# A change to a kernel

A Trainium2 kernel in Tile. Each change is traced through the code before it is run; then its result is given, and at the end why.

## The inputs

From the reference program:

~~~python
D_MODEL = 1024
BATCH = 1
SEQ = 256
DEPTH = 1
HG_HEADS = 8
HG_DK = 128
HG_DV = 128
HG_WIDTH = HG_HEADS * HG_DK
HG_VWIDTH = HG_HEADS * HG_DV
HG_CHUNK = 64
NORM_EPS = 1e-5
RW_HEAD = 64
RW_HEADS = D_MODEL // RW_HEAD
RW_WIDTH = RW_HEADS * RW_HEAD
DECAY_LORA = 64
AAA_LORA = 64
MV_LORA = 32
GATE_LORA = 128
RW_LN_EPS = 64e-5
RW_SPLITS = (RW_WIDTH, RW_WIDTH, RW_WIDTH, DECAY_LORA, DECAY_LORA, AAA_LORA, GATE_LORA)
RW_COLS = 3 * RW_WIDTH + 2 * DECAY_LORA + AAA_LORA + GATE_LORA
IN_SPLITS = (HG_WIDTH, HG_WIDTH, HG_WIDTH, HG_VWIDTH, HG_VWIDTH, RW_COLS, D_MODEL, D_MODEL)
IN_COLS = 3 * HG_WIDTH + 2 * HG_VWIDTH + RW_COLS + 2 * D_MODEL
N_EXPERTS = 32
TOP_K = 4
D_EXPERT = D_MODEL
SWIGLU_ALPHA = 1.702
SWIGLU_LIMIT = 7.0
MOE_BLOCK = 256
DN_ALPHA = (2 * DEPTH) ** 0.25
DN_BETA = (8 * DEPTH) ** -0.25
kernel_name = 'hgrn2_rwkv7_gated_moe_deepnorm_encoder'
~~~

The reference program's inputs, by name, type and shape:

~~~text
x: float32 [1, 256, 1024]
w_in: float32 [1, 1024, 10560]
hg_lb_logits: float32 [1, 1024]
hg_norm_w: float32 [1, 128]
rw_mu: float32 [1, 3392]
rw_w0: float32 [1, 2, 1024]
rw_w_up: float32 [1, 2, 64, 1024]
rw_a0: float32 [1, 1024]
rw_a_up: float32 [1, 64, 1024]
rw_g_up: float32 [1, 128, 1024]
rw_k_k: float32 [1, 1024]
rw_k_a: float32 [1, 1024]
rw_r_k: float32 [1, 16, 64]
rw_lnx_w: float32 [1, 1024]
rw_lnx_b: float32 [1, 1024]
rw_v_down: float32 [0, 1024, 32]
rw_v_up: float32 [0, 32, 1024]
rw_v0: float32 [0, 1024]
proj_a: float32 [1, 1024, 1024]
proj_b: float32 [1, 1024, 1024]
w_out: float32 [1, 1024, 1024]
ln1_g: float32 [1, 1024]
ln1_b: float32 [1, 1024]
router_w: float32 [1, 1024, 32]
router_b: float32 [1, 32]
moe_w1: float32 [1, 32, 1024, 2048]
moe_b1: float32 [1, 32, 2048]
moe_w2: float32 [1, 32, 1024, 1024]
moe_b2: float32 [1, 32, 1024]
ln2_g: float32 [1, 1024]
ln2_b: float32 [1, 1024]
~~~

## The kernel

This version passes the check below. Parts that the changes do not touch are left out, as marked.

~~~python
import math
from contextlib import ExitStack
import concourse.bass as bass
import concourse.tile as tile
from concourse import mybir
from concourse._compat import with_exitstack
F32 = mybir.dt.float32
F32R = mybir.dt.float32r
BF16 = mybir.dt.bfloat16
I32 = mybir.dt.int32
AF = mybir.ActivationFunctionType
OP = mybir.AluOpType
PSUM = bass.MemoryType.PSUM
P = 128
S = 256
D = 1024
KT = 8
KAPPA = math.exp(-0.5)
ALPHA = 2.0 ** 0.25
NE = 32
C_HQ, C_FF, C_FB, C_HI, C_OG = 0, 1024, 2048, 3072, 4096
C_RW = 5120
C_LORA = C_RW + 3072
C_GA, C_GB = 8512, 9536
STEPS = 8
QUARTER = 90.0
NW = 3
RB = 3
LA = 3
NG = 4
def rb(h):
    return 64 * (1 - h)
def qb(h, d):
    return rb(h) + (32 if d == 0 else 0)
def qk(h, d):
    return rb(h) + (0 if d == 0 else 32)
@with_exitstack
def tile_encoder(ctx: ExitStack, tc: tile.TileContext, A, out):
    nc = tc.nc
    V, SC, G, T = nc.vector, nc.scalar, nc.gpsimd, nc.tensor
    const = ctx.enter_context(tc.tile_pool(name="const", bufs=1))
    jp = const.tile([P, P], I32, name="jp")
    G.iota(jp, pattern=[[1, P]], base=0, channel_multiplier=-1)
    ident = const.tile([P, P], F32, name="ident")
    V.tensor_scalar(ident, jp, 0.0, None, op0=OP.is_equal)
    tri = const.tile([P, P], F32, name="tri")
    V.tensor_scalar(tri, jp, 0.0, None, op0=OP.is_gt)
    ones = const.tile([P, P], F32, name="ones")
    V.memset(ones, 1.0)
    w_in = A["w_in"][0]
    def rsqrt(pool, src, n, scale, eps, floor=False):
        s = pool.tile([P, n], F32, name="nw_s")
        if floor:
            V.tensor_scalar(s, src, eps, None, op0=OP.max)
        else:
            V.tensor_scalar(s, src, scale, eps, op0=OP.mult, op1=OP.add)
        y = pool.tile([P, n], F32, name="nw_y")
        t = pool.tile([P, n], F32, name="nw_t")
        V.tensor_scalar(y.bitcast(I32), s.bitcast(I32), 1, None, op0=OP.logical_shift_right)
# ... lines 60 to 66 left out
    ps = front.enter_context(tc.tile_pool(name="ps", bufs=3, space=PSUM))
    fc = front.enter_context(tc.tile_pool(name="fc", bufs=1))
    def bank(tag, bufs=None):
        return ps.tile([P, 512], F32, name="bank_" + tag, tag=tag, bufs=bufs)
    bd, bs, bc, bh, by = (lambda t=t, n=n: bank(t, n) for t, n in (("d", 3), ("p", 1), ("c", 2), ("h", 1), ("y", 1)))
    def cp(eng, out, in_):
        if eng is SC:
            SC.activation(out, in_, AF.Copy)
        else:
            eng.tensor_copy(out, in_)
    late = ctx.enter_context(tc.tile_pool(name="late", bufs=1, side="right"))
    X = late.tile([P, KT, S], F32, name="xT0", tag="r", bufs=4)
    obT = late.tile([P, KT, S], F32, name="obT", tag="r", bufs=4)
    oaT = late.tile([P, KT, S], F32, name="oaT", tag="r", bufs=4)
    ring = front.enter_context(tc.tile_pool(name="ring", bufs=3))
    def split(hi, lo, src, eng):
        SC.activation(hi, src, AF.Copy)
        eng.tensor_tensor(out=lo, in0=src, in1=hi.bitcast(F32), op=OP.subtract)
    hlp = [None]
    recent = [None]
    def run_all(gen):
        try:
            while True:
                next(gen)
        except StopIteration as s:
            return s.value
    def dense(*args, **kw):
        return run_all(dense_parts(*args, **kw))
    def dense_parts(w, c0, mov, tok=False, tiles=(0, 1)):
# ... lines 96 to 98 left out
        for kh in range(2):
            wt = ring.tile([P, 4, 256], F32, name="wt")
            recent[0] = nc.sync.dma_start(out=wt, in_=w[512 * kh:512 * kh + 512, c0:c0 + 256].rearrange("(k p) n -> p k n", p=P))
            for kq in range(2):
                wq = wt[:, 2 * kq:2 * kq + 2, :]
                if pair:
                    wh = hlp[0].tile([P, 2, 256], F32R, name="wh")
                    wl = hlp[0].tile([P, 2, 256], F32R, name="wl")
# ... lines 107 to 121 left out
    ld = tc.alloc_tile_pool(name="ld", bufs=1)
    x_tok = ld.tile([P, 2, D], F32, name="x_tok")
# ... lines 124 to 126 left out
    prm = ld.tile([P, P], F32, name="prm")
# ... lines 128 to 145 left out
    for k in range(0, KT, 2):
        b = bd()
        for kk in range(2):
            for t in range(2):
                T.transpose(out=b[:, kk * 256 + t * P:kk * 256 + (t + 1) * P],
                            in_=x_tok[:, t, (k + kk) * P:(k + kk + 1) * P], identity=ident)
        cp((V, SC)[k // 2 % 2], X[:, k:k + 2, :], b.rearrange("p (k s) -> p k s", k=2))
    nrow = n
    b = bs()
    T.transpose(out=b[:, :nrow], in_=prm[:nrow, :], identity=ident[:nrow, :nrow])
    pv = fc.tile([P, nrow], F32, name="pv")
    V.tensor_copy(pv, b[:, :nrow])
    hm = fc.tile([P, nrow], F32, name="hm")
    V.tensor_scalar(hm, pv, 0.5, None, op0=OP.mult)
    om = fc.tile([P, nrow], F32, name="om")
# ... lines 161 to 163 left out
    id64 = fc.tile([P, 64], F32, name="id64")
    V.tensor_tensor(out=id64, in0=ident[:, 0:64], in1=ident[:, 64:128], op=OP.add)
    blk = fc.tile([P, P], F32, name="blk")
    V.memset(blk, 0.0)
    V.memset(blk[0:64, 0:64], 1.0)
    V.memset(blk[64:128, 64:128], 1.0)
    jm = ld.tile([P, 32], F32, name="jm")
# ... lines 171 to 173 left out
    smask = fc.tile([P, 2, 64], F32, name="smask")
# ... lines 175 to 178 left out
    umask = fc.tile([P, 4], I32, name="umask")
# ... lines 180 to 183 left out
    half = fc.tile([P, 2], F32, name="half")
    m16 = fc.tile([P, 32], F32, name="m16")
    V.memset(m16, 0.0)
    pi = fc.tile([P, 1], I32, name="pi")
    G.iota(pi, pattern=[[0, 1]], base=0, channel_multiplier=1)
    V.tensor_scalar(pi, pi, 16, None, op0=OP.bitwise_and)
# ... lines 190 to 195 left out
    reset = fc.tile([P, S], F32, name="reset")
    V.memset(reset, 1.0)
    V.memset(reset[:, 0:S:32], 0.0)
    ii = ld.tile([P, 2, 32], I32, name="ii")
    G.iota(ii[:, 0, :], pattern=[[0, 32]], base=0, channel_multiplier=1)
    G.iota(ii[:, 1, :], pattern=[[1, 32]], base=0, channel_multiplier=0)
    xo = ld.tile([P, 32], I32, name="xo")
    V.tensor_tensor(out=xo, in0=ii[:, 0, :], in1=ii[:, 1, :], op=OP.bitwise_xor)
    V.tensor_scalar(xo, xo, 31, None, op0=OP.bitwise_and)
    lmask = fc.tile([P, 6, 32], I32, name="lmask")
    V.tensor_scalar(lmask[:, 0, :], xo, 0, None, op0=OP.is_equal)
    xs = ld.tile([P, 32], I32, name="xs")
    for l in range(5):
        V.tensor_scalar(xs, xo, l, None, op0=OP.logical_shift_right)
        V.tensor_scalar(lmask[:, l + 1, :], xs, 1, None, op0=OP.is_equal)
    gb1 = late.tile([P, 16], F32, name="gb1")
    V.tensor_copy(gb1, pv[:, row["g1"]:row["g1"] + 16])
    rwt = late.tile([P, KT, NE], F32, name="rwt")
    nc.scalar.dma_start(out=rwt, in_=A["router_w"][0].rearrange("(k p) e -> p k e", p=P))
    rbt = late.tile([P, NE], F32, name="rbt")
    rsrc = A["router_b"][0]
    nc.scalar.dma_start(out=rbt, in_=bass.AP(tensor=rsrc.tensor, offset=rsrc.offset, ap=[[0, P], [1, NE]]))
    def col(t, name, j=0):
        return t[:, row[name] + j:row[name] + j + 1]
    hl = pv[:, row["hl"]:row["hl"] + 8]
    sm = fc.tile([P, 4, 8], F32, name="sm")
    V.tensor_tensor(out=sm[:, 0], in0=hl, in1=hl, op=OP.subtract)
    SC.activation(sm[:, 1], sm[:, 0], AF.Exp)
    V.reciprocal(sm[:, 0], sm[:, 1])
    V.tensor_tensor(out=sm[:, 2], in0=sm[:, 0], in1=sm[:, 1], op=OP.mult)
    lbt = fc.tile([P, 2, 8], F32, name="lbt")
    V.tensor_tensor(out=lbt[:, 0], in0=sm[:, 2], in1=sm[:, 2], op=OP.subtract)
    V.tensor_scalar(lbt[:, 1], lbt[:, 0], -0.5, 0.5, op0=OP.mult, op1=OP.add)
    V.tensor_tensor(out=lbt[:, 0], in0=lbt[:, 0], in1=lbt[:, 1], op=OP.add)
    ld.release()
    bias = late.tile([P, 4, 768], BF16, name="bias")
    sel = late.tile([P, 32], BF16, name="sel")
    V.tensor_tensor(out=sel, in0=ident[:, 0:32], in1=ident[:, 64:96], op=OP.add)
    V.tensor_tensor(out=sel, in0=sel, in1=ident[:, 96:128], op=OP.add)
    def split_biases(tmp, g):
        bg = bias[:, g]
        fg = tmp.tile([P, 2, STEPS, 2, 32], F32, name="BK").rearrange("p d i s t -> p (d i s t)")[:, :768]
        for c0, src in ((0, A["moe_b1"][0]), (512, A["moe_b2"][0])):
            n = src.shape[1] // 4
            with tc.issue_after(recent[0].ins):
                nc.scalar.dma_start(out=fg[:, c0:c0 + n], in_=bass.AP(tensor=src.tensor, offset=src.offset + 32 * g * n,
                                                                      ap=[[0, 4], [n, 32], [1, n]]))
        SC.activation(bg, fg, AF.Copy)
        V.tensor_tensor(out=fg, in0=fg, in1=bg, op=OP.subtract)
        SC.activation(bg[64:128], fg[64:128], AF.Copy)
        V.tensor_tensor(out=bg[96:128], in0=fg[96:128], in1=bg[96:128], op=OP.subtract)
    sh = front.enter_context(tc.tile_pool(name="sh", bufs=1))
    pads = [fc.tile([P, S + 2], F32, name=f"pad{i}") for i in range(2)]
# ... lines 249 to 251 left out
    def shift(dst, src, name, j=0, n=P):
        pad = pads[npad[0] % 2]
        npad[0] += 1
        cp(SC, pad[:n, 1:S + 1], src)
        t1 = sh.tile([P, S], F32, name="sh_t")
        SC.activation(t1[:n], src, AF.Copy, scale=col(om, name, j)[:n])
        s = sh.tile([P, S], F32, name="sh_s")
        V.tensor_tensor(out=s[:n], in0=pad[:n, 0:S], in1=pad[:n, 2:S + 2], op=OP.add)
        V.scalar_tensor_tensor(out=dst, in0=s[:n], scalar=col(hm, name, j)[:n], in1=t1[:n],
                               op0=OP.mult, op1=OP.add)
    def sigmoid(dst, src, bias=None):
        SC.activation(dst, src, AF.Tanh, scale=0.5, **({} if bias is None else dict(bias=bias)))
        V.tensor_scalar(dst, dst, 0.5, 0.5, op0=OP.mult, op1=OP.add)
    lora = fc.tile([P, 3, S], F32, name="lora")
    b = lora1
    shift(lora[:, 0, :], b[:, :S], "muw")
    shift(lora[:64, 1, :], b[:64, S:], "mua", n=64)
    SC.activation(lora[:, 0, :], lora[:, 0, :], AF.Tanh)
    b = lora2
    shift(lora[:, 2, :], b[:, S:], "mug")
    sigmoid(lora[:, 2, :], lora[:, 2, :])
    done = set()
    box = {}
    def dense_stream(rw, tmp, hp):
# ... lines 276 to 284 left out
        for t_ in ("A", "B"):
            g = late.tile([P, 2, 512], F32, name="gate2", tag=t_)
# ... lines 287 to 289 left out
        for n, t_ in enumerate(("kt", "k0", "sq", "sg")):
            yield from gate_part(C_GA + 256 * n, [tmp.tile([P, 512], F32, name="gate", tag=t_)])
            split_biases(tmp, n)
        done.add("gates")
    def prepare_stream(rw, tmp):
        for c in range(4):
            yield ("at", c * QUARTER + 15)
            yield ("need", f"run{c - 2}")
            yield ("need", f"k{c}")
            yield from rwkv_prepare(c, rw, tmp)
    def mix_stream(hp):
        for c in range(4):
            yield ("at", c * QUARTER + 50)
            yield ("need", f"in{c}")
            yield from hgrn_mix(c, hp)
            done.add(f"mix{c}")
        hp.release()
        pools["s"] = ctx.enter_context(tc.tile_pool(name="ringS", bufs=1, side="right")), 2
        done.add("ring")
    def run_stream(rw, W):
        for c in range(4):
            yield ("at", c * QUARTER + 70)
            yield ("need", f"inv{c}")
            yield from rwkv_run(c, rw, W)
            done.add(f"run{c}")
# ... lines 315 to 337 left out
    def rwkv_columns(qi, rw, tmp):
        kt = tmp.tile([P, 2, S], F32, name="kt")
        AS = late.tile([P, 2, 2, S], F32, name="AS", tag="A")
        vT = rw.tile([P, 2, S], F32, name="vT")
        box[f"col{qi}"] = kt, AS, vT
        def column(i, dst):
            b = yield from dense_parts(w_in, C_RW + 1024 * i + 256 * qi, X)
            for r in range(2):
                shift(dst[:, r], b[:, r * S:(r + 1) * S], "mu", 8 * i + 2 * qi + r)
            done.add("krv"[(1, 0, 2).index(i)] + str(qi))
        for i in (1, 0, 2):
            yield from column(i, (AS[:, :, 1], kt, vT)[i])
    def rwkv_prepare(qi, rw, tmp):
        kt, AS, vT = box[f"col{qi}"]
        L = [late.tile([P, 2, 16, 64], F32, name="L", tag="l", bufs=4) for _ in range(2)]
        Y = rw.tile([P, 16, 32], F32, name="Y", bufs=2)
        bon = rw.tile([P, 2, S], F32, name="bon", bufs=2)
        BS = rw.tile([P, 2, STEPS - 1, 2, 64], F32, name="BS", bufs=2)
        scl = rw.tile([P, 2, 2, STEPS - 1], F32, name="scl", bufs=2)
        vt = rw.tile([P, 2, 2, P], F32, name="vt", bufs=2)
        box[f"prep{qi}"] = L, Y, vt, bon, BS, scl
        cq = slice(256 * qi, 256 * qi + 256)
        wup = tmp.tile([P, 256], F32, name="wup")
        nc.scalar.dma_start(out=wup, in_=A["rw_w_up"][0].rearrange("a l n -> (a l) n")[:, cq])
        aup = tmp.tile([64, 256], F32, name="aup")
        nc.scalar.dma_start(out=aup, in_=A["rw_a_up"][0][:, cq])
        KB = late.tile([P, 2, 2, S], F32, name="KB", tag="B")
        k0 = tmp.tile([P, 2, S], F32, name="k0")
        sq = tmp.tile([P, 2, S], F32, name="sq")
# ... lines 367 to 378 left out
        for r in range(2):
            for t in range(2):
                for h in range(2):
                    n = 4 * r + 2 * t + h
                    T.matmul(b[64 * h:64 * h + 64, r * S + t * P:r * S + (t + 1) * P],
                             lhsT=rs[:, n:n + 1].to_broadcast([P, 64]), rhs=ident, start=True, stop=True)
        V.tensor_tensor(out=AS[:, :, 0], in0=k0, in1=b.rearrange("p (r s) -> p r s", r=2), op=OP.mult)
        sqb = tmp.tile([P, 2, S], F32, name="sqb", tag="sq")
# ... lines 387 to 389 left out
        for t in range(2):
            for r in range(2):
                T.transpose(out=b[:, (2 * t + r) * P:(2 * t + r + 1) * P], in_=vT[:, r, t * P:(t + 1) * P], identity=ident)
        cp(V, vt.rearrange("p t r c -> p (t r c)"), b)
        yield 1
        def pair(r):
# ... lines 396 to 398 left out
            sg = tmp.tile([P, 2, S], F32, name="sg", tag="sg")
            b = bs()
            for d in range(2):
                T.matmul(b[:, d * S:(d + 1) * S], lhsT=wup[64 * d:64 * d + 64, cj],
                         rhs=lora[64 * d:64 * d + 64, 0, :], start=True, stop=True)
                SC.activation(sg[:, d, :], b[:, d * S:(d + 1) * S], AF.Tanh, scale=0.5,
                              bias=col(hm, "w0", 8 * d + j))
            V.tensor_scalar(sg, sg, 0.5, 0.5, op0=OP.mult, op1=OP.add)
            at = tmp.tile([P, S], F32, name="at")
            b = bs()
            T.matmul(b[:, :S], lhsT=aup[:, cj], rhs=lora[:64, 1, :], start=True, stop=True)
            sigmoid(at, b[:, :S], col(hm, "a0", j))
            yield 1
# ... lines 412 to 422 left out
            ee = late.tile([P, 2048], F32, name="ee", tag="e")
# ... lines 424 to 427 left out
            E = ee[:, 0:1024].rearrange("p (a s) -> p a s", a=4)
            csv = cs.rearrange("p (c t) -> p c t", t=32)
            V.scalar_tensor_tensor(out=E[:, 1:3, :].rearrange("p d (c t) -> p (d c) t", t=32),
                                   in0=csv[:, :, 31:32].to_broadcast([P, 16, 32]), scalar=-0.5, in1=csv,
                                   op0=OP.mult, op1=OP.add)
            V.tensor_tensor(out=E[:, 0:4:3, :], in0=E[:, 1:3, :], in1=sg, op=OP.subtract)
            yield 2
            hc = tmp.tile([P, 2, 7], F32, name="hc")
# ... lines 436 to 438 left out
            sc_ = scl[:, r]
            SC.activation(sc_, hc, AF.Exp, scale=-0.5 * KAPPA)
            EXB = ee[:, 1024:1536].rearrange("p (a s) -> p a s", a=2)
            SC.activation(EXB[:, 0], E[:, 1], AF.Exp, scale=KAPPA)
            SC.activation(EXB[:, 1], E[:, 3], AF.Exp, scale=-KAPPA)
            SC.activation(E[:, 0:2], E[:, 0:2], AF.Exp, scale=-KAPPA)
            SC.activation(E[:, 2:4], E[:, 2:4], AF.Exp, scale=KAPPA)
            yield 2
            BK = tmp.tile([P, 2, STEPS, 2, 32], F32, name="BK")
# ... lines 448 to 481 left out
        def inverse():
            ee = late.tile([P, 2048], F32, name="ee", tag="e")
            Q = ee[:, 0:512].rearrange("p (n t) -> p n t", n=16)
            N = tmp.tile([P, 16, 16], F32, name="N", tag="k0")
            R = tmp.tile([P, 64], F32, name="R")
            RS = tmp.tile([P, 16, 32], F32, name="RS", tag="sg")
            def blocks(ap, q, d):
                v = ap.rearrange("p n (u t) -> p t u n", u=2)
                return v if d == 0 else v[:, ::-1, ::-1, :]
# ... lines 491 to 512 left out
            XB = ee[:, 512:1024].rearrange("p (n t) -> p n t", n=16)
# ... lines 514 to 540 left out
    def rwkv_run(qi, rw, W):
        L, Y, vt, bon, BS, scl = box[f"prep{qi}"]
        gup = rw.tile([P, 256], F32, name="gup")
# ... lines 544 to 549 left out
        def values(i):
            for d in range(2):
                c = 7 - i if d else i
                for h in range(2):
                    cp(SC, W[qk(h, d):qk(h, d) + 32, i % NW, :, 2 * h + d, :],
                       vt[32 * (c % 4):32 * (c % 4) + 32, c // 4, :, 64 * h:64 * h + 64])
        def outputs(i):
            for r in range(2):
                for h in range(2):
                    for d in range(2):
                        c = 7 - i if d else i
                        T.matmul(yv[32 * (c % 4):32 * (c % 4) + 32, c // 4, r, h, :], lhsT=L[h][:, d, 8 * r + i, 32:64],
                                 rhs=W[:, i % NW, r, 2 * h + d, :], start=c % 4 not in begun, stop=i >= 6 and r + h == 2)
                        begun.add(c % 4)
        def step_operand(i):
            Zi = rw.tile([P, 2, 2, 2, 64], F32, name="Z", bufs=3)
            b = bc()
            bv = b[:, :256].rearrange("p (r c) -> p r c", r=2)
            for r in range(2):
                T.transpose(out=bv[:, r, :], in_=BS[:, r, i].rearrange("p d t -> p (d t)"), identity=ident)
            for h in range(2):
                hs = slice(64 * h, 64 * h + 64)
                for r in range(2):
                    if r:
                        for d in range(2):
                            SC.activation(Zi[hs, r, h, d], id64[hs], AF.Copy, scale=scl[hs, r, d, i:i + 1])
                    else:
                        G.tensor_tensor(out=Zi[hs, r, h], in0=id64[hs].unsqueeze(1).to_broadcast([64, 2, 64]),
# ... lines 578 to 581 left out
        def chain():
# ... lines 583 to 588 left out
            for i in range(STEPS):
# ... lines 590 to 593 left out
                yield 0.7
                g_ps = bc()
                for r in range(2):
                    for h in range(2):
# ... lines 598 to 601 left out
                g = rw.tile([P, 2, 64], F32, name="gs")
                cp(V, g, g_ps[:, 0:128].rearrange("p (r v) -> p r v", r=2))
                yield 0.7
                u_ps = bc()
                for r in range(2):
                    for h in range(2):
# ... lines 608 to 615 left out
                if i == STEPS - 1:
                    outputs(i)
                    break
                b = bc()
                s_ps = b[:, 0:256].rearrange("p (r d v) -> p r d v", r=2, d=2)
                for r in range(2):
# ... lines 622 to 630 left out
        def finish():
            st = rw.tile([P, 8, 6], F32, name="gn_st")
            mv = rw.tile([P, 8, 2], F32, name="gn_mv")
# ... lines 634 to 636 left out
            for n in range(8):
                V.bn_aggr(mv[:, n, :], st[:, n, :])
            yield 1
            rs = rsqrt(rw, mv[:, :, 1], 8, 1.0, 64e-5)
            yn = rw.tile([P, 4, P], F32, name="yn", tag="Z", bufs=3)
            ynv = yn.rearrange("p a (h v) -> p (a h) v", h=2)
            for n in range(8):
                V.tensor_scalar(ynv[:, n, :], yg[:, n, :], mv[:, n, 0:1], rs[:, n:n + 1],
                                op0=OP.subtract, op1=OP.mult)
            yield 2
            b = bc()
            for r in range(2):
                for t in range(2):
                    T.transpose(out=b[:, r * S + t * P:r * S + (t + 1) * P], in_=yn[:, 2 * t + r, :], identity=ident)
            b2 = bc()
            for r in range(2):
                j = 2 * qi + r
                T.matmul(b2[:, r * S:(r + 1) * S], lhsT=gup[:, r * P:(r + 1) * P], rhs=lora[:, 2, :],
                         start=True, stop=True)
                V.scalar_tensor_tensor(out=bon[:, r], in0=b[:, r * S:(r + 1) * S], scalar=col(pv, "lw", j),
# ... lines 657 to 662 left out
    def hgrn_in(g, hp):
        N2 = 2 * S
        q = hp.tile([P, N2], F32, name="hq", tag="hq")
        FT = hp.tile([P, 2, N2], F32, name="FT")
        b = yield from dense_parts(w_in, C_HQ + 256 * g, X)
        cp(V, q, b)
        for d, c in ((1, C_FF), (0, C_FB)):
            b = yield from dense_parts(w_in, c + 256 * g, X)
            SC.activation(FT[:, d], b, AF.Tanh, scale=0.5)
            for hh in range(2):
                f = FT[:, d, hh * S:(hh + 1) * S]
                jj = 2 * g + hh
                SC.activation(f, f, AF.Identity, scale=lbt[:, 1, jj:jj + 1], bias=lbt[:, 0, jj:jj + 1])
        done.add(f"f{g}")
        vt = hp.tile([P, 2, 256], F32, name="hv")
        og = hp.tile([P, N2], F32, name="og")
# ... lines 679 to 682 left out
        b = yield from dense_parts(w_in, C_OG + 256 * g, X)
        SC.activation(og, b, AF.Tanh, scale=0.5)
        V.scalar_tensor_tensor(out=og, in0=og, scalar=1.0, in1=b, op0=OP.add, op1=OP.mult)
        done.add(f"og{g}")
    def hgrn_mix(g, hp):
        N2 = 2 * S
        q, FT, vt, og = box[f"in{g}"]
        QQ = hp.tile([P, 2, N2], F32, name="QQ")
        KK = hp.tile([P, 2, N2], F32, name="KK")
        V.tensor_tensor(out=QQ, in0=FT, in1=q.unsqueeze(1).to_broadcast([P, 2, N2]), op=OP.mult)
        V.tensor_scalar(KK[:, ::-1, :], FT, -1.0, 1.0, op0=OP.mult, op1=OP.add)
        As = hp.tile([P, 4, 32], F32, name="As")
        Am = hp.tile([P, 2, 2, S], F32, name="Am")
        def pick(tt, h):
            base = tt[:, 0, :]
            return bass.AP(tensor=base.tensor, offset=base.offset,
                           ap=[base.ap[0], [2 * h, N2 // (2 * h)], [N2 + h, 2], [1, h]])
        def tpick(tt, nb, h, off, st):
            base = tt[:, 0, :]
            return bass.AP(tensor=base.tensor, offset=base.offset + off,
                           ap=[base.ap[0], [2, N2 // (2 * h)], [st, 2], [0, h]])
        def sub(ap, tok, n, h):
            nb = max(1, n // (2 * h))
            b0 = tok // (2 * h)
            return ap[:, b0:b0 + nb]
        b = bh()
        bv = b[:, :128].rearrange("p (a t) -> p a t", a=4)
# ... lines 710 to 717 left out
        yield 1
        nb = N2
        for l in range(8):
            h = 1 << l
            qa, ka = pick(QQ, h), pick(KK, h)
            if l < 5:
                KS = hp.tile([P, N2], F32, name="KS", tag="hq")
# ... lines 725 to 754 left out
            elif l == 6:
                b = bh()
                bv = b[:, :256].rearrange("p (a s t) -> p a s t", a=2, s=2)
                for hh in range(2):
                    for sh_ in range(2):
                        for sd in range(2):
                            s0 = hh * S + P * sh_ + 64 * sd
                            t0 = hh * S + P * sh_ + 64 * (1 - sd)
                            T.matmul(bv[64 * sd:64 * sd + 64, hh, sh_, :], lhsT=KK[:, sd, s0:s0 + 64],
                                     rhs=QQ[:, 1 - sd, t0:t0 + 64], start=True, stop=True)
                for sd in range(2):
                    r0 = slice(64 * sd, 64 * sd + 64)
                    for sh_ in range(2):
                        c0 = P * sh_ + 64 * (1 - sd)
                        cp(V, Am[r0, sh_, :, c0:c0 + 64], bv[r0, :, sh_, :])
            else:
# ... lines 771 to 779 left out
            if l < 7:
                st = (FT[:, 1, 0:1].offset - FT[:, 0, 0:1].offset)
                (V, V, G)[l % 3].tensor_tensor(out=qa, in0=qa, in1=tpick(FT, nb, h, 1, st - 1), op=OP.mult)
                V.tensor_tensor(out=ka, in0=ka, in1=tpick(FT, nb, h, st + 1, -st - 1), op=OP.mult)
                if l < 6:
                    nb //= 2
                    (V, G)[l % 2].tensor_tensor(out=FT[:, :, :nb], in0=FT[:, :, 0:2 * nb:2], in1=FT[:, :, 1:2 * nb:2],
                                    op=OP.mult)
            yield 2.5
        yield ("need", f"og{g}")
        b = bh()
        ov = b.rearrange("p (a c) -> p a c", c=P)
        for hh in range(2):
            for tt in range(2):
                for t in range(2):
                    T.matmul(ov[:, 2 * hh + tt, :], lhsT=Am[:, t, hh, tt * P:(tt + 1) * P],
                             rhs=vt[:, t, hh * P:(hh + 1) * P], start=t == 0, stop=t == 1)
        ms = hp.tile([P, 4], F32, name="hms")
        on = hp.tile([P, 4, P], F32, name="hon", tag="hq")
        for a in range(4):
            SC.activation(on[:, a, :], ov[:, a, :], AF.Square, accum_out=ms[:, a:a + 1])
        yield 2
        rs = rsqrt(hp, ms, 4, 1.0 / P, 1e-5)
        for a in range(4):
            V.tensor_scalar(on[:, a, :], ov[:, a, :], rs[:, a:a + 1], None, op0=OP.mult)
        yield 2
        b = bh()
        for a in range(4):
            T.transpose(out=b[:, a * P:(a + 1) * P], in_=on[:, a, :], identity=ident)
        for hh in range(2):
            V.scalar_tensor_tensor(out=oaT[:, 2 * g + hh, :], in0=b[:, hh * S:(hh + 1) * S], scalar=col(hm, "hn"),
                                   in1=og[:, hh * S:(hh + 1) * S], op0=OP.mult, op1=OP.mult)
    tmp = tc.alloc_tile_pool(name="tmp", bufs=1)
    hp = tc.alloc_tile_pool(name="hp", bufs=1, side="right")
    gates = []
    def gate_part(w, tiles):
        for n, g in enumerate(tiles):
            b = yield from dense_parts(w_in, w + 256 * n, X)
            fetch()
            SC.activation(g, b, AF.Tanh, scale=0.5)
            gates.append(g)
    NA, NBB = 4, RB
    w1d, w2d = A["moe_w1"][0], A["moe_w2"][0]
    order = "llssellpprrrppqqrbbb"
    pools = dict(r=(late, 4), l=(late, 4), e=(late, 1))
    turn = [0]
    def slot(shape):
        key = order[turn[0] % len(order)]
        turn[0] += 1
        pool, n_ = pools[key]
        return pool.tile(shape, F32, name="ring_" + key, tag=key, bufs=n_)
    def at(src, e):
        return src[e] if isinstance(e, int) else src[bass.ds(e, 1)].squeeze(0)
    def load(e, n):
        if n < KT:
            t = slot([P, 2 * D])
            nc.sync.dma_start(out=t, in_=at(w1d, e)[n * P:(n + 1) * P, :])
        else:
            t = slot([P, 2, D])
            k = 2 * (n - KT)
            nc.sync.dma_start(out=t, in_=at(w2d, e)[k * P:(k + 2) * P, :].rearrange("(k p) n -> p k n", p=P))
        return t
    ahead = []
    seq = [(0, n) for n in range(KT)]
    for e in range(NE):
        nxt = [(e + 1, n) for n in range(KT) if e < NE - 1]
        seq += nxt[:LA] + [(e, n) for n in range(KT, 12)] + nxt[LA:]
    steps = [0]
    def fetch(n=None):
        if n is None:
            n = (2, 1, 2, 2, 0)[steps[0]] if steps[0] < 5 else 1
            steps[0] += 1
        for _ in range(n):
            i = len(ahead)
            if i >= order.index("b"):
                return
            k = order[i]
            m = order[:i].count(k)
            want = dict(l="run2" if m < 2 else "run3", s="ring", e="e", p="runs" if m < NA - 2 else "m", q="m",
                        r=("gates", "gates", "ob", "oa")[m % 4])[k]
            if want not in done:
                return
            with tc.issue_after(recent[0].ins):
                ahead.append(load(*seq[i]))
    with tc.tile_pool(name="rw", bufs=1) as rw:
        W = rw.tile([P, NW, 2, 4, 64], F32, name="W")
        for h in range(2):
            for d in range(2):
                G.memset(W[qb(h, d):qb(h, d) + 32, :, :, 2 * h + d, :], 0.0)
        interleave([(dense_stream(rw, tmp, hp), 1.2), (prepare_stream(rw, tmp), 0.6),
                    (mix_stream(hp), 1.3), (run_stream(rw, W), 2)])
    done.add("runs")
    ringA = ctx.enter_context(tc.tile_pool(name="ringA", bufs=1, side="right"))
    pools.update(p=(ringA, NA), q=(ringA, 2))
    def deviations(pool, st):
        mv = pool.tile([P, 2, 2], F32, name="ln_mv")
        for t in range(2):
            V.bn_aggr(mv[:, t, :], st[:, t].rearrange("p a b -> p (a b)"))
        sd = rsqrt(pool, mv[:, :, 1], 2, 1.0, 1e-5)
        nb = pool.tile([P, 2], F32, name="ln_nb")
        V.scalar_tensor_tensor(out=nb, in0=mv[:, :, 0], scalar=-1.0, in1=sd, op0=OP.mult, op1=OP.mult)
        return mv, sd, nb
    lg = late.tile([P, 2, NE + 4], F32, name="lg")
    V.memset(lg[:, :, NE:], -3.0e38)
    radd = late.tile([P, 2, NE], F32, name="radd")
    b = by()
    for k in range(KT):
        T.matmul(b[:, NE:2 * NE], lhsT=gb1[:, 8 + k:9 + k].to_broadcast([P, P]), rhs=rwt[:, k, :],
                 start=k == 0, stop=False)
    V.tensor_tensor(out=rwt, in0=rwt, in1=gb1[:, 0:8].unsqueeze(2).to_broadcast([P, KT, NE]), op=OP.mult)
    for k in range(KT):
        T.matmul(b[:, 0:NE], lhsT=ones, rhs=rwt[:, k, :], start=False, stop=k == KT - 1)
    V.tensor_copy(radd.rearrange("p a e -> p (a e)"), b[:, :2 * NE])
    V.tensor_tensor(out=radd[:, 1], in0=radd[:, 1], in1=rbt, op=OP.add)
    with tc.tile_pool(name="mg", bufs=1) as mg, tc.tile_pool(name="hlp", bufs=4) as hlp[0]:
        obh, obl = (ringA.tile([P, KT, S], F32R, name=n_, tag="q", bufs=2) for n_ in ("obh", "obl"))
        oah, oal = (ringA.tile([P, KT, S], F32R, name=n_, tag="p", bufs=NA) for n_ in ("oah", "oal"))
        for which, (hi, lo, o, wp) in enumerate(((obh, obl, obT, A["proj_b"][0]),
                                                 (oah, oal, oaT, A["proj_a"][0]))):
            for g in range(4):
                js = slice(2 * g, 2 * g + 2)
                split(hi[:, js], lo[:, js], o[:, js], V)
            done.add("oa" if which else "ob")
            if which:
                mh, ml = (ringA.tile([P, KT, S], F32R, name=n_, tag="q", bufs=2) for n_ in ("mh", "ml"))
            for g in range(4):
                b = dense(wp, 256 * g, (hi, lo))
                fetch()
                gt = gates[4 * which + g]
                V.scalar_tensor_tensor(out=gt, in0=gt, scalar=1.0, in1=b, op0=OP.add, op1=OP.mult)
                if which:
                    js = slice(2 * g, 2 * g + 2)
                    V.tensor_tensor(out=gt, in0=gt, in1=gates[g], op=OP.add)
                    gv = gt.rearrange("p (k s) -> p k s", k=2)
                    SC.activation(mh[:, js], gv, AF.Copy, scale=0.5)
                    V.scalar_tensor_tensor(out=ml[:, js], in0=gv, scalar=0.5, in1=mh[:, js].bitcast(F32),
                                           op0=OP.mult, op1=OP.subtract)
        st = mg.tile([P, 2, 4, 6], F32, name="ln_st")
        logits = by()
        x1 = [late.tile([P, D], F32, name="x1", tag=t_) for t_ in ("A", "B")]
        for t in range(2):
            nc.scalar.dma_start(out=x1[t], in_=xsrc[:, t, :])
        for g in range(4):
            b = dense(A["w_out"][0], 256 * g, (mh, ml), tok=True)
            fetch()
            c = slice(256 * g, 256 * g + 256)
            for t in range(2):
                V.scalar_tensor_tensor(out=x1[t][:, c], in0=x1[t][:, c], scalar=ALPHA,
                                       in1=b[:, 256 * t:256 * t + 256], op0=OP.mult, op1=OP.add)
                V.bn_stats(st[:, t, g, :], x1[t][:, c])
            b = bh()
            for k in range(2):
                for t in range(2):
                    T.transpose(out=b[:, k * 256 + t * P:k * 256 + (t + 1) * P],
                                in_=x1[t][:, g * 256 + k * P:g * 256 + (k + 1) * P], identity=ident)
            xT = tmp.tile([P, 2, S], F32, name="xT", tag=("kt", "k0")[g % 2])
            SC.activation(xT.rearrange("p k s -> p (k s)"), b, AF.Copy)
            for k in range(2):
                for t in range(2):
                    T.matmul(logits[:, t * NE:(t + 1) * NE], lhsT=xT[:, k, t * P:(t + 1) * P], rhs=rwt[:, 2 * g + k, :],
                             start=g + k + t == 0, stop=g + k + t == 5)
        done.add("m")
        fetch(20)
        mv, sd, nb = deviations(mg, st)
        for t in range(2):
            V.scalar_tensor_tensor(out=lg[:, t, :NE], in0=radd[:, 0], scalar=nb[:, t:t + 1], in1=radd[:, 1],
                                   op0=OP.mult, op1=OP.add)
            V.scalar_tensor_tensor(out=lg[:, t, :NE], in0=logits[:, t * NE:(t + 1) * NE], scalar=sd[:, t:t + 1],
                                   in1=lg[:, t, :NE], op0=OP.mult, op1=OP.add)
        SC.activation(x1[1], x1[1], AF.Identity, scale=sd[:, 1:2], bias=nb[:, 1:2])
        V.tensor_scalar(x1[0], x1[0], mv[:, 0, 0:1], sd[:, 0:1], op0=OP.subtract, op1=OP.mult)
    tmp.release()
    front.close()
    mo = ctx.enter_context(tc.tile_pool(name="mo", bufs=1))
    m2 = ctx.enter_context(tc.tile_pool(name="m2", bufs=2))
    pools["b"] = (ctx.enter_context(tc.tile_pool(name="ringB", bufs=1)), NBB)
    ps_acc = ctx.enter_context(tc.tile_pool(name="ps_acc", bufs=1, space=PSUM))
    ps_w = ctx.enter_context(tc.tile_pool(name="ps_w", bufs=1, space=PSUM))
    def tpb():
        return ps_w.tile([P, 512], F32, name="tpb")
    def ypb():
        return ps_w.tile([P, 512], F32, name="ypb")
    def hpb():
        return ps_w.tile([P, 512], F32, name="hpb", bufs=2)
    def four():
        return [[ps_acc.tile([P, 512], F32, name=f"acc{t}{j}") for j in range(2)] for t in range(2)]
    gbr = mo.tile([32, P], F32, name="gbr")
    for i, name in enumerate(("ln1_g", "ln1_b", "ln2_g", "ln2_b")):
        nc.scalar.dma_start(out=gbr[8 * i:8 * i + 8, :], in_=A[name][0].rearrange("(q n) -> q n", n=P))
    io64 = mo.tile([P, 64], F32, name="io64")
    G.iota(io64, pattern=[[1, 64]], base=1, channel_multiplier=0, allow_small_or_imprecise_dtypes=True)
    top = mo.tile([P, 2, 8], F32, name="top")
    mk = mo.tile([P, 2, NE], F32, name="mk")
    gate = mo.tile([P, 2, NE], F32, name="gate")
    posm = mo.tile([P, 2, NE], F32, name="posm")
    ngm = mo.tile([P, 2], F32, name="ngm")
    gs = mo.tile([P, 2], F32, name="gsum")
    rep = mo.tile([P, 2, NE + 4], F32, name="rep")
    for t in range(2):
        V.max(out=top[:, t, :], in_=lg[:, t, :NE])
    V.memset(top[:, :, 4:8], -3.0e38)
    for t in range(2):
        V.match_replace(out=rep[:, t, :], in_to_replace=top[:, t, :], in_values=lg[:, t, :], imm_value=3.0e38)
    V.tensor_tensor(out=mk, in0=rep[:, :, :NE], in1=lg[:, :, :NE], op=OP.not_equal)
    b = tpb()
    T.matmul(b[:, 0:NE], lhsT=tri, rhs=mk[:, 0, :], start=True, stop=True)
    T.matmul(b[:, NE:2 * NE], lhsT=tri, rhs=mk[:, 1, :], start=True, stop=False)
    T.matmul(b[:, NE:2 * NE], lhsT=ones, rhs=mk[:, 0, :], start=False, stop=True)
    V.scalar_tensor_tensor(out=posm, in0=b[:, :2 * NE].rearrange("p (t e) -> p t e", t=2), scalar=1.0, in1=mk,
                           op0=OP.add, op1=OP.mult)
    V.tensor_scalar(ngm, top[:, :, 0], -1.0, None, op0=OP.mult)
    for t in range(2):
        SC.activation(gate[:, t, :], lg[:, t, :NE], AF.Exp, bias=ngm[:, t:t + 1])
    V.tensor_tensor(out=gate, in0=gate, in1=mk, op=OP.mult)
    V.tensor_reduce(gs, gate, axis=mybir.AxisListType.X, op=OP.add)
    V.reciprocal(gs, gs)
    V.tensor_tensor(out=gate, in0=gate, in1=gs.unsqueeze(2).to_broadcast([P, 2, NE]), op=OP.mult)
    def spread(o, i, c):
        for q in range(4):
            r = 8 * i + 4 * c + q
            T.matmul(o[:, q * P:(q + 1) * P], lhsT=ident[:32, r:r + 1].to_broadcast([32, P]), rhs=gbr,
                     start=q == 0, stop=q == 3)
    batches = [list(range(0, 2))] + [list(range(e, min(e + NG, NE))) for e in range(2, NE, NG)]
    GAIN = 14
    def slots_of(es):
        oh = m2.tile([P, 2, NG, 64], F32, name="oh", bufs=1)
        n = len(es)
        V.tensor_tensor(out=oh[:, :, :n], in0=io64.unsqueeze(1).unsqueeze(1).to_broadcast([P, 2, n, 64]),
                        in1=posm[:, :, es[0]:es[0] + n].unsqueeze(3).to_broadcast([P, 2, n, 64]), op=OP.is_equal)
        return oh
    def gated(oh, es):
        ohg = m2.tile([P, 2, NG, 64], F32, name="ohg", bufs=1)
        n = len(es)
        G.tensor_tensor(out=ohg[:, :, :n], in0=oh[:, :, :n],
                        in1=gate[:, :, es[0]:es[0] + n].unsqueeze(3).to_broadcast([P, 2, n, 64]), op=OP.mult)
        return ohg
    def pick_tokens(oh, ne, bare):
        xg = m2.tile([P, KT, NG, 64], F32, name="xg")
        def part(k):
            b = tpb()
            bv = b.rearrange("p (k e s) -> p k e s", k=2, s=64)
            for kk in range(2):
                n = k + kk
                for t in range(2):
                    T.matmul(b[:, kk * 256:kk * 256 + ne * 64], lhsT=x1[t][:, n * P:(n + 1) * P],
                             rhs=oh[:, t, :ne].rearrange("p e s -> p (e s)"), start=t == 0, stop=t == 1)
            for kk in range(2):
                n = k + kk
                if bare:
                    SC.activation(xg[:, n, :ne], bv[:, kk, :ne], AF.Identity, scale=gb1[:, n:n + 1], bias=gb1[:, 8 + n:9 + n])
                else:
                    SC.activation(xg[:, n, :ne], bv[:, kk, :ne], AF.Copy)
        return xg, [lambda k=k: part(k) for k in range(0, KT, 2)]
    def places(ohg, ei):
        ot = m2.tile([P, S], F32R, name="ot")
        sg = m2.tile([P, 1], F32, name="slotg")
        b = tpb()
        for t in range(2):
            for j in range(2):
                T.matmul(b[64 * j:64 * j + 64, t * P:(t + 1) * P], lhsT=ohg[:, t, ei, :], rhs=ident,
                         start=True, stop=True)
        SC.activation(b[:, :S], b[:, :S], AF.Copy, accum_out=sg)
        V.tensor_scalar(ot, b[:, :S], 0.0, None, op0=OP.is_gt)
        return ot, sg
    class Expert:
        def __init__(self, xg, ei, ws, bias1, bias2):
            self.xg, self.ei, self.bias1, self.bias2 = xg, ei, bias1, bias2
            self.w1 = ws[:KT]
            self.w2 = [ws[KT + k // 2][:, k % 2] for k in range(KT)]
        def first(self, ks):
            if ks[0] == 0:
                self.hbs = [hpb(), hpb()]
                self.bias1(self.hbs)
            for k in ks:
                for cc in range(2):
                    for j in range(2):
                        c0 = j * 1024 + cc * 512
                        T.matmul(self.hbs[cc][64 * j:64 * j + 64, :], lhsT=self.xg[:, k, self.ei, :],
                                 rhs=self.w1[k][:, c0:c0 + 512], start=False, stop=k == KT - 1)
        def places(self, ohg):
            self.ot, self.sg = places(ohg, self.ei)
        def activate(self):
            self.act = act = m2.tile([P, 512], F32, name="act", bufs=1)
            glu = [m2.tile([P, 256], F32, name="glu") for _ in range(2)]
            sgm = [m2.tile([P, 256], F32, name="sgm") for _ in range(2)]
            lin = [act[:, cc * 256:cc * 256 + 256] for cc in range(2)]
            for cc in range(2):
                V.tensor_scalar(glu[cc], self.hbs[cc][:, 0:512:2], 7.0, None, op0=OP.min)
                V.tensor_scalar(lin[cc], self.hbs[cc][:, 1:512:2], 7.0, -7.0, op0=OP.min, op1=OP.max)
                SC.activation(sgm[cc], glu[cc], AF.Sigmoid, scale=1.702)
            for cc in range(2):
                V.scalar_tensor_tensor(out=lin[cc], in0=lin[cc], scalar=1.0, in1=glu[cc], op0=OP.add, op1=OP.mult)
                V.tensor_tensor(out=lin[cc], in0=lin[cc], in1=sgm[cc], op=OP.mult)
        def transpose(self):
            self.aT = m2.tile([P, 4, P], F32, name="aT", bufs=1)
            b = tpb()
            for c in range(4):
                T.transpose(out=b[:, c * P:(c + 1) * P], in_=self.act[:, c * P:(c + 1) * P], identity=ident)
            SC.activation(self.aT.rearrange("p c s -> p (c s)"), b, AF.Copy)
        def second(self):
            yb = ypb()
            self.bias2(yb)
            for k, j in ([(k, j) for k in range(6) for j in range(2)] + [(k, j) for j in range(2) for k in (6, 7)]):
                T.matmul(yb[64 * j:64 * j + 64, :], lhsT=self.aT[:, k % 4, 64 * (k // 4):64 * (k // 4) + 64],
                         rhs=self.w2[k][:, j * 512:(j + 1) * 512], start=False, stop=k == KT - 1)
            yh = m2.tile([P, 512], F32R, name="yh", bufs=1)
            yl = m2.tile([P, 512], F32R, name="yl", bufs=1)
            SC.activation(yh, yb, AF.Copy, scale=self.sg)
            V.scalar_tensor_tensor(out=yl, in0=yb, scalar=self.sg, in1=yh.bitcast(F32), op0=OP.mult, op1=OP.subtract)
            self.y = yh, yl
        def scatter(self, acc, first, last):
            for n, y in enumerate(self.y):
                for t in range(2):
                    for j in range(2):
                        T.matmul(acc[t][j], lhsT=self.ot[64 * j:64 * j + 64, t * P:(t + 1) * P],
                                 rhs=y[64 * j:64 * j + 64, :], start=first and n == 0, stop=last and n == 1)
    def bias_parts(e):
        bt, r = bias[:, e // 8], 4 * (e % 8)
        def pick(q):
            return sel[:, r + q:r + q + 1].to_broadcast([P, 64])
        def bias1(hbs):
            for cc in range(2):
                for j in range(2):
                    T.matmul(hbs[cc][64 * j:64 * j + 64, :], lhsT=pick(2 * j + cc), rhs=bt[:, 0:512], start=True, stop=False)
        def bias2(yb):
            for c in range(2):
                for j in range(2):
                    T.matmul(yb[64 * j:64 * j + 64, c * 256:(c + 1) * 256], lhsT=pick(2 * j + c), rhs=bt[:, 512:768],
                             start=c == 0, stop=False)
        return bias1, bias2
    def bias_rows(e):
        def pick(q):
            return ident[0:4, q:q + 1].to_broadcast([4, 64])
        def bias1(hbs):
            b1r = m2.tile([4, 512], F32, name="b1r", tag="aT", bufs=1)
            nc.scalar.dma_start(out=b1r, in_=at(A["moe_b1"][0], e).rearrange("(q n) -> q n", q=4))
            for cc in range(2):
                for j in range(2):
                    T.matmul(hbs[cc][64 * j:64 * j + 64, :], lhsT=pick(2 * j + cc), rhs=b1r, start=True, stop=False)
        def bias2(yb):
            b2r = m2.tile([4, 256], F32, name="b2r", tag="glu")
            nc.scalar.dma_start(out=b2r, in_=at(A["moe_b2"][0], e).rearrange("(q n) -> q n", q=4))
            for c in range(2):
                for j in range(2):
                    T.matmul(yb[64 * j:64 * j + 64, c * 256:(c + 1) * 256], lhsT=pick(2 * j + c), rhs=b2r,
                             start=c == 0, stop=False)
        return bias1, bias2
    acc = four()
    aid = mo.tile([P, P], F32, name="aid")
    fin = mo.tile([P, 2, D], F32, name="fin", tag="fin")
    def gains2():
        for i in range(2):
            for c in range(2):
                b = tpb()
                spread(b, 2 + i, c)
                SC.activation(fin[:, i, c * 512:(c + 1) * 512], b, AF.Copy)
    cnt = mo.tile([P, 1], F32, name="cnt")
    cnti = mo.tile([P, 1], I32, name="cnti")
    def weights(e):
        while seq.index((e, 11)) >= len(ahead):
            ahead.append(load(*seq[len(ahead)]))
        return [ahead[seq.index((e, n))] for n in range(12)]
    def begin(e):
        b = batches[which[e]]
        return Expert(picked[which[e]][0], e - b[0], weights(e), *bias_parts(e))
    def counts():
        b = tpb()
        for t in range(2):
            T.matmul(b[:, :NE], lhsT=ones, rhs=mk[:, t, :], start=t == 0, stop=t == 1)
        V.tensor_reduce(cnt, b[:, :NE], axis=mybir.AxisListType.X, op=OP.max)
        V.tensor_copy(cnti, cnt)
    def residual():
        V.tensor_scalar(aid, ident, ALPHA, None, op0=OP.mult)
        for i, op in ((0, OP.mult), (1, OP.add)):
            for c in range(2):
                b = tpb()
                spread(b, i, c)
                for t in range(2):
                    xs = x1[t][:, c * 512:(c + 1) * 512]
                    V.tensor_tensor(out=xs, in0=xs, in1=b, op=op)
        for t in range(2):
            for j in range(2):
                T.matmul(acc[t][j], lhsT=aid, rhs=x1[t][:, j * 512:(j + 1) * 512], start=False, stop=False)
    which = {e: n for n, b in enumerate(batches) for e in b}
    with tc.manual_schedule(engines={mybir.EngineType.PE, mybir.EngineType.DVE, mybir.EngineType.Activation}):
# ... lines 1165 to 1210 left out
    with tc.If(most > 64):
# ... lines 1212 to 1214 left out
        for blk_ in range(1, S // 64):
            with tc.For_i(0, NE, 1) as e:
                pc = m2.tile([P, 2, 2], F32, name="pc")
                oh = m2.tile([P, 2, NG, 64], F32, name="oh", bufs=1)
                ohg = m2.tile([P, 2, NG, 64], F32, name="ohg", bufs=1)
# ... lines 1220 to 1243 left out
    st = mo.tile([P, 2, 2, 6], F32, name="ln_st2")
# ... lines 1245 to 1248 left out
    mv = mo.tile([P, 2, 2], F32, name="ln_mv2")
    for t in range(2):
        V.bn_aggr(mv[:, t, :], st[:, t].rearrange("p a b -> p (a b)"))
    nm = mo.tile([P, 2], F32, name="ln_nm")
    V.tensor_scalar(nm, mv[:, :, 0], -1.0, None, op0=OP.mult)
    f = [[x1[t][:, c * 512:(c + 1) * 512] for c in range(2)] for t in range(2)]
    cols = [slice(c * 512, c * 512 + 512) for c in range(2)]
    for c in range(2):
        SC.activation(f[1][c], acc[1][c], AF.Identity, bias=nm[:, 1:2])
        G.tensor_tensor(out=f[1][c], in0=f[1][c], in1=fin[:, 0, cols[c]], op=OP.mult)
    sd = rsqrt(mo, mv[:, :, 1], 2, 1.0, 1e-5)
    for c in range(2):
        V.scalar_tensor_tensor(out=f[0][c], in0=acc[0][c], scalar=nm[:, 0:1], in1=fin[:, 0, cols[c]],
                               op0=OP.add, op1=OP.mult)
    for t in range(2):
        for c in range(2):
            V.scalar_tensor_tensor(out=f[t][c], in0=f[t][c], scalar=sd[:, t:t + 1], in1=fin[:, 1, cols[c]],
                                   op0=OP.mult, op1=OP.add)
            (nc.sync, nc.scalar)[t].dma_start(out=osrc[:, t, cols[c]], in_=f[t][c])
_INS = ['x', 'w_in', 'hg_lb_logits', 'hg_norm_w', 'rw_mu', 'rw_w0', 'rw_w_up', 'rw_a0', 'rw_a_up', 'rw_g_up',
        'rw_k_k', 'rw_k_a', 'rw_r_k', 'rw_lnx_w', 'rw_lnx_b', 'proj_a', 'proj_b', 'w_out', 'ln1_g', 'ln1_b',
        'router_w', 'router_b', 'moe_w1', 'moe_b1', 'moe_w2', 'moe_b2', 'ln2_g', 'ln2_b']
def kernel(**inputs):
# ... lines 1272 to 1276 left out
    for name in _INS:
        a = _np.ascontiguousarray(inputs[name])
        arrays[f"in_{name}_dram"] = a
        aps[name] = nc.dram_tensor(f"in_{name}_dram", a.shape, mybir.dt.from_np(a.dtype), kind="ExternalInput").ap()
    out = nc.dram_tensor("out_0_dram", (1, S, D), F32, kind="ExternalOutput").ap()
# ... lines 1282 to 1286 left out
~~~

## The check

Each version is built for the chip and then run in the instruction-level simulator with its race detector on. The run must end, and the outputs must be finite and agree with the reference within bounds. A version can fail by a data race, a semaphore race, a deadlock, NaN or inf, wrong values, a read of memory that it has not written, or a refusal by the build. The simulator fills memory that was never written with NaN and refuses most reads of bytes that still belong to an earlier tile. Tile gives a tile its slot at its first write; tiles of one tag take their slots in the order in which the code first writes them, while other ready work may be reordered; a deadlock over slots is found when the kernel is built.

## Change 1, to the kernel above

~~~diff
--- before.py
+++ after.py
@@ -938,6 +938,9 @@
                 for t in range(2):
                     T.matmul(logits[:, t * NE:(t + 1) * NE], lhsT=xT[:, k, t * P:(t + 1) * P], rhs=rwt[:, 2 * g + k, :],
                              start=g + k + t == 0, stop=g + k + t == 5)
+        b = bc()
+        for n in range(5):
+            T.matmul(b, lhsT=ident, rhs=lora[:, 0:2].rearrange("p a s -> p (a s)"), start=True, stop=True)
         done.add("m")
         fetch(20)
         mv, sd, nb = deviations(mg, st)
@@ -946,8 +949,8 @@
                                    op0=OP.mult, op1=OP.add)
             V.scalar_tensor_tensor(out=lg[:, t, :NE], in0=logits[:, t * NE:(t + 1) * NE], scalar=sd[:, t:t + 1],
                                    in1=lg[:, t, :NE], op0=OP.mult, op1=OP.add)
-        SC.activation(x1[1], x1[1], AF.Identity, scale=sd[:, 1:2], bias=nb[:, 1:2])
-        V.tensor_scalar(x1[0], x1[0], mv[:, 0, 0:1], sd[:, 0:1], op0=OP.subtract, op1=OP.mult)
+        for t in range(2):
+            SC.activation(x1[t], x1[t], AF.Identity, scale=sd[:, t:t + 1], bias=nb[:, t:t + 1])
     tmp.release()
     front.close()
     mo = ctx.enter_context(tc.tile_pool(name="mo", bufs=1))
~~~

### Trace

1. The hunks, in order.
   - Hunk 1, after the `logits` loop and before `done.add("m")`: `b = bc()` takes a tile of PSUM tag `c` (`bufs=2`, `[P, 512]` F32, one bank). Five matmuls then write it, with stationary `ident` `[128,128]` F32 and moving `lora[:, 0:2]` viewed as `[128, 512]`. Nothing reads `b`.
   - Hunk 2: the normalisation of `x1[0]` moves from `V.tensor_scalar` (subtract `mv`, multiply `sd`) to `SC.activation` with Identity, scale `sd[:, 0:1]`, bias `nb[:, 0:1]`. `x1[1]` keeps its formula.

2. Names and lifetime in hunk 1. `bc` is the lambda over `bank("c", 2)` from pool `ps`, which is in `front`. `front.close()` comes after the hunk, so the pool is open. `lora` is `fc.tile([P, 3, S], F32, name="lora")`; `fc` is also in `front` and has `bufs=1`, and no printed line allocates a second `lora`. Its bytes are still its own.

3. Is every byte of `lora[:, 0:2]` written? Slab 0: `shift(lora[:, 0, :], b[:, :S], "muw")` writes 128 partitions by 256, and a Tanh follows in place. Slab 1: `shift(lora[:64, 1, :], b[:64, S:], "mua", n=64)`. Inside `shift` the destination write is `V.scalar_tensor_tensor(out=dst, in0=s[:n], ...)`, with `dst` of 64 partitions. So slab 1 is written on partitions 0 to 63 only.

4. Could another line write `lora[64:128, 1, :]`? Apart from the fills of step 3, the printed uses are `shift(lora[:, 2, :], b[:, S:], "mug")` and `sigmoid(lora[:, 2, :], ...)` on slab 2; the read `rhs=lora[64 * d:64 * d + 64, 0, :]` on slab 0; `rhs=lora[:64, 1, :]` in `pair`, a read limited to the lower half; and `rhs=lora[:, 2, :]` in `finish`. The allocation and its fills are consecutive printed lines with no memset among them. The omitted regions after it are bodies of streams and the MoE part; their contents are not visible, but the printed code consumes slab 1 only as `:64`, which fits an upper half that nobody fills.

5. What does the added read meet there? The moving operand spans partitions 0 to 127 and columns 0 to 511. Columns 256 to 511 on partitions 64 to 127 are the unwritten quarter: 64 partitions by 1024 bytes. The simulator fills never-written memory with NaN; if an earlier tile held those bytes, the read is of bytes that still belong to it. A [64-partition] write does not claim the other half. Either way the first of the five matmuls reads memory this tile never wrote.

6. Would the NaN spread to an output instead? The product lands in `b`, which has no reader; a NaN moving value multiplied by `ident` zeros would poison columns 256 to 511 in every output partition, but only in that bank. Hence the symptom is the read itself and not an output NaN.

7. Shapes and dtype otherwise: moving free size is 2 × 256 = 512, the limit for one bank; stationary and moving are both F32; the output is F32 PSUM. Merging `a` and `s` is contiguous within a row of 768 elements. Each matmul has `start=True`, so there is no accumulation across the five; the Trainium skill's PSUM page has such a matmul clear the bank's bits and overwrite. Legal as an instruction.

8. Does the extra tag `c` tile block a slot? The last `bc()` users are `b` and `b2` in `finish` of quarter 3, whose printed transposes feed a `scalar_tensor_tensor` on VectorE; the rest of that function is left out. Tile releases a slot after all accessors, and the new tile's five writers are all queued PE work, so its own release before `front.close()` depends on nothing further. No cycle follows.

9. Hunk 2 arithmetic: `nb` is `mean * -1 * sd`, from `scalar_tensor_tensor(out=nb, in0=mv[:, :, 0], scalar=-1.0, in1=sd, ...)`. Then `sd * x + nb = (x - mean) * sd`, the removed expression up to rounding. `nb[:, 0:1]` is written, since the instruction covers both columns. Scale and bias as `[P, 1]` operands are what ScalarE takes, and the old line did so for `t = 1`. `mv` is still returned and still named; losing its later read removes only a dependency on it.

10. Order on `x1[0]`: writers were the `w_out` loop on VectorE, readers the transposes; Tile tracks these accesses and places the waits, whichever engine normalises. Nothing races.

11. Weighing: hunk 2 is sound. Hunk 1 reads `lora[64:128, 1, :]`, which only `lora[:64, 1, :]` precedes, on every schedule. The forecast is a failure by a read of unwritten memory, at the first added matmul; a clean run would need an unseen fill of that half.

Verdict before the run: it reads memory that it has not written, or goes out of bounds (chance of passing: 4 in 100).

### Result

The version read memory that it had not written, or went out of bounds.

~~~text
RuntimeError: Attempt to read data for sbuf tensor lora_252 (id: 44) accessed memory that's partially uninitialized
~~~

## Trying a fix

Steps 3 to 5 found this fault: `lora_252` is the tile `lora`, and its partially uninitialized bytes are `lora[64:128, 1, :]`, inside the added `rhs=lora[:, 0:2]`. That half can be filled; a memset keeps the five matmuls at 128 partitions by 512 columns.

~~~diff
--- before.py
+++ after.py
@@ -264,4 +264,5 @@
         V.tensor_scalar(dst, dst, 0.5, 0.5, op0=OP.mult, op1=OP.add)
     lora = fc.tile([P, 3, S], F32, name="lora")
+    V.memset(lora[64:128, 1, :], 0.0)
     b = lora1
     shift(lora[:, 0, :], b[:, :S], "muw")
~~~

The memset fills the missing 64 by 256 block, and the two `shift` calls fill the rest of slabs 0 and 1, so the moving operand is wholly written. It adds no tile and no bytes. It becomes the first write of `lora`, which has `bufs=1` and likely its own tag, so no slot cycle is expected. The added bank has no reader, and the new `x1[0]` formula is equal up to rounding. A fault hidden behind the read is unlikely. Chance of passing: 95 in 100.

The patched version passed the check.

The run confirms that the upper half of slab 1 was the missing part, and that the extra tag `c` tile and both Identity activations pass with it; it was not run on a chip. The memset gives those bytes a value. Since no printed line reads `b`, by the code it changes no output and only quiets the check. It adds one VectorE instruction and gives up no part of the change. Limiting both operands to their first 64 partitions would also avoid the read. That `lora` has its own tag was likely, not shown.

## Why change 1 failed

The rule is the simulator's: a matmul's read must find written bytes, and a write to some partitions of a tile does not cover the others. Before the change, the printed reads of slab 1 stopped at partition 63, as its fill does, so the unfilled half was never asked for.

On a chip the first form would put stale or non-finite bytes into columns 256 to 511 of `b`, which no printed line reads before the tag is released, so by the code only the checker objects (not run on a chip).

The trace in hindsight. The forecast was right, by the real cause. Steps 3 to 5 decided it. Step 4 leaned in part on left-out lines for the absence of another writer of `lora[64:128, 1, :]`; the message and the pass after that half was filled close that doubt. Step 5 left open whether the bytes were unwritten or an earlier tile's; the message says uninitialized. Step 8 also rested partly on unseen lines of `finish`; the patched version keeps `b = bc()` and the five matmuls, so slot blocking is settled for this check. The patched version also keeps the Identity activation on both `x1` tiles, which agrees with step 9, though no run tested that hunk alone. Step 10 listed the accesses to `x1[0]` incompletely: the `nc.scalar.dma_start(out=x1[t], ...)` also writes it, and `V.bn_stats` also reads it. Tile tracks these too, so its conclusion stands.

To carry over. Compare the partitions and columns of an added read with those of the writes before it: here the printed lines fill and read slab 1 of `lora` only as `:64`.
